# A change to a kernel

A Trainium2 kernel in raw Bass. Each change is traced through the code before it is run; then its result is given, and at the end why.

## The inputs

From the reference program:

~~~python
D_MODEL = 2048
BATCH = 1
SEQ = 256
DEPTH = 1
DEC_BATCH = 8
DEC_SEQ = 1
PAST_LEN = 2048
PAGE_SIZE = 128
D_MIX = D_MODEL
D_HGRN = D_MIX // 2
HGRN_DK = 128
HGRN_DV = 128
HGRN_HEADS = D_HGRN // HGRN_DV
D_FORGET = HGRN_HEADS * HGRN_DK
D_POOL = D_MIX - D_HGRN
POOL_WINDOWS = (2, 4, 8, 16)
N_POOL = len(POOL_WINDOWS)
D_PG = D_POOL // N_POOL
POOL_BUF = max(POOL_WINDOWS) - 1
D_IN = 2 * D_FORGET + 2 * D_HGRN + D_POOL
D_FF = -(-(8 * D_MODEL) // (3 * 256)) * 256
PLE_DIM = 256
CHUNK = 16
EPS = 1e-6
kernel_name = "hymba_hgrn2_multiscale_pool_decoder"
_drawn_inputs = setup_inputs
def setup_inputs(seed: int = 0) -> dict:
    key = jax.random.key(seed)
    ks = jax.random.split(key, 20)
    f32 = jnp.float32
    def nrm(k, shape, scale):
        return jax.random.normal(k, shape, f32) * scale
    def gain(k, shape):
        return 1.0 + 0.02 * jax.random.normal(k, shape, f32)
    return {
        'x_prompt': nrm(ks[0], (BATCH, SEQ, D_MODEL), 1.0),
        'x_sample': nrm(ks[1], (DEC_BATCH, DEC_SEQ, D_MODEL), 1.0),
        'state_hgrn': nrm(ks[2], (DEPTH, DEC_BATCH, HGRN_HEADS, HGRN_DK, HGRN_DV), 0.5),
        'state_pool': nrm(ks[3], (DEPTH, DEC_BATCH, POOL_BUF, D_POOL), 1.0),
        'p_prompt': nrm(ks[4], (DEPTH, BATCH, SEQ, PLE_DIM), 1.0),
        'p_sample': nrm(ks[5], (DEPTH, DEC_BATCH, DEC_SEQ, PLE_DIM), 1.0),
        'g_mix': gain(ks[6], (DEPTH, D_MODEL)),
        'w_in': nrm(ks[7], (DEPTH, D_MODEL, D_IN), D_MODEL ** -0.5),
        'lb_logits': nrm(ks[8], (DEPTH, D_FORGET), 0.5),
        'g_head': gain(ks[9], (DEPTH, HGRN_DV)),
        'w_pool': nrm(ks[10], (DEPTH, N_POOL, D_PG, D_PG), D_PG ** -0.5),
        'pool_scale': gain(ks[11], (DEPTH, D_POOL)),
        'w_out': nrm(ks[12], (DEPTH, D_MIX, D_MODEL), D_MIX ** -0.5),
        'g_ffn': gain(ks[13], (DEPTH, D_MODEL)),
        'w_gate_up': nrm(ks[14], (DEPTH, D_MODEL, 2 * D_FF), D_MODEL ** -0.5),
        'w_down': nrm(ks[15], (DEPTH, D_FF, D_MODEL), D_FF ** -0.5),
        'w_ple': nrm(ks[16], (DEPTH, PLE_DIM, D_MODEL), PLE_DIM ** -0.5),
        'g_ple': gain(ks[17], (DEPTH, D_MODEL)),
        'w_ple_gate': nrm(ks[18], (DEPTH, D_MODEL, D_MODEL), D_MODEL ** -0.5),
        'g_final': gain(ks[19], (D_MODEL,)),
    }
def setup_inputs(seed=0):
    import zlib
    import numpy as np
    out = dict(_drawn_inputs(seed))
    spreads = {}
    factors = {'g_head': 7.106, 'pool_scale': 5.444, 'g_ffn': 4.746, 'g_ple': 7.438, 'g_final': 2.91}
    for name, (base, spread) in spreads.items():
        noise = np.random.default_rng([zlib.crc32(name.encode()), seed]).standard_normal(out[name].shape)
        drawn = base * np.exp(spread * noise) if base else spread * noise
        out[name] = __import__('jax').numpy.asarray(drawn.astype(out[name].dtype))
    for name, factor in factors.items():
        out[name] = (out[name] * factor).astype(out[name].dtype)
    return out
~~~

## The kernel

This version passes the check below. Parts that the changes do not touch are left out, as marked.

~~~python
from contextlib import ExitStack
import numpy as np
import concourse.bass as bass
from concourse import mybir
ALU = mybir.AluOpType
ACT = mybir.ActivationFunctionType
F32 = mybir.dt.float32
F16 = mybir.dt.float16
U8 = mybir.dt.uint8
P = 128
D = 2048
KT = D // P
SEQ = 256
NSAMP = 8
TOK = SEQ + NSAMP
HEADS = 8
DK = 128
PAIRS = HEADS // 2
WINDOWS = (2, 4, 8, 16)
POOL_BUF = max(WINDOWS) - 1
PLE = 256
DFF = 5632
FT = DFF // P
EPS = 1e-6
LEVELS = 8
COLS = 512
BLOCK_KT = 2
TPG = COLS // P
RAW_SLOTS = 4
HL_SLOTS = 8
AHEAD = 4
WSCALE = 1024.0
NSCALE = 8.0
# ... lines 34 to 41 left out
VEC_AT = {}
for _name, _n in VEC_ROWS:
    VEC_AT[_name] = (sum(n for _, n in VEC_ROWS[:len(VEC_AT)]), _n)
NVEC = sum(n for _, n in VEC_ROWS)
class Stage:
    def __init__(self, prev, groups, bpg, closed=False, vstep=None, after_pad=False, dmas=1):
        self.dmas = dmas
        self.groups, self.bpg, self.closed, self.after_pad = groups, bpg, closed, after_pad
# ... lines 50 to 58 left out
        self.t_end = self.t0 + TPG * closings
# ... lines 60 to 84 left out
S_IN = Stage(None, 10, 8)
S_POOL = Stage(S_IN, 1, 2, closed=True)
S_OUT = Stage(S_POOL, 4, 8)
S_PLE = Stage(S_OUT, 1, 4, closed=True)
S_FFN = Stage(S_PLE, DFF // 256, 8, dmas=2)
S_DOWN = Stage(S_FFN, 4, FT // BLOCK_KT, vstep=24)
S_GATE = Stage(S_DOWN, 4, 8, after_pad=True)
# ... lines 92 to 121 left out
def drain_of(name):
    return JOBS[JOB[name]][1], drained_value(JOB[name])
def build(nc, io):
    with ExitStack() as ctx:
        def sb(name, shape, dt=F32):
            return ctx.enter_context(nc.sbuf_tensor(name, shape, dt))
        def sem(name):
            return ctx.enter_context(nc.semaphore(name))
# ... lines 130 to 137 left out
        n_hi = nrm[:, 0:KT * TOK // 2].bitcast(F16).rearrange("p (k t) -> p k t", t=TOK)
        n_lo = nrm[:, KT * TOK // 2:].bitcast(F16).rearrange("p (k t) -> p k t", t=TOK)
        m_hi = mix[:, 0:KT * TOK // 2].bitcast(F16).rearrange("p (k t) -> p k t", t=TOK)
        m_lo = mix[:, KT * TOK // 2:].bitcast(F16).rearrange("p (k t) -> p k t", t=TOK)
        x_tok = xe[:, 0:2 * D].rearrange("p (a d) -> p a d", a=2)
        x_smp = xe[0:NSAMP, 2 * D:3 * D]
        e_all = xe[:, 0:KT * TOK].rearrange("p (k t) -> p k t", t=TOK)
# ... lines 145 to 148 left out
        pd_all = u_all
# ... lines 150 to 152 left out
        xn_tok = big[:, 0:2 * D].rearrange("p (a d) -> p a d", a=2)
        xn_smp = big[0:NSAMP, 2 * D:3 * D]
        ple_tok = big[:, 3 * D:3 * D + 2 * PLE].rearrange("p (a d) -> p a d", a=2)
        ple_smp = big[0:NSAMP, 3 * D + 2 * PLE:3 * D + 3 * PLE]
        vec_rows = big[0:NVEC, 3 * D + 3 * PLE:3 * D + 3 * PLE + P]
        junk = big[:, 4 * D:5 * D]
# ... lines 159 to 162 left out
        pd_hi = nrm[:, 0:HEADS * TOK // 2].bitcast(F16).rearrange("p (k t) -> p k t", t=TOK)
        pd_lo = nrm[:, HEADS * TOK // 2:HEADS * TOK].bitcast(F16).rearrange("p (k t) -> p k t", t=TOK)
# ... lines 165 to 180 left out
        o_tok = sb("o_tok", [P, HEADS, 2, P])
        gate_t = sb("gate_t", [P, TPG, TOK])
        a32 = sb("a32", [P, 2, TOK])
        tg32 = sb("tg32", [P, 2, TOK])
        ident = sb("ident", [P, P])
        ones = sb("ones", [P, P])
# ... lines 187 to 191 left out
        vec = sb("vec", [P, NVEC])
        gm8 = sb("gm8", [P, KT])
        gf8 = sb("gf8", [P, KT])
        gh8 = sb("gh8", [P, 1])
        ps8 = sb("ps8", [P, 8])
        lbt = sb("lbt", [P, 4, 8])
        nomlb = sb("nomlb", [P, 8])
        ss = sb("ss", [P, 3])
        rs = sb("rs", [P, 3])
        rt = sb("rt", [P, HEADS * 2])
        ss_o = sb("ss_o", [P, HEADS, 2])
        rs_o = sb("rs_o", [P, HEADS, 2])
# ... lines 204 to 206 left out
        pt_hi = sb("pt_hi", [P, 2, TOK], F16)
        pt_lo = sb("pt_lo", [P, 2, TOK], F16)
        u_last = o_tok[0:POOL_BUF + NSAMP, 4:8].rearrange("p h a v -> p (h a v)")
        h_sq, h_ssq = a32[:, 0, :], a32[:, 1, :]
        rstd_bc = gate_t[:, TPG - 1, :]
        acc = ctx.enter_context(nc.psum_tensor("acc", [P, TPG, 512], F32))
        wrk = ctx.enter_context(nc.psum_tensor("wrk", [P, JOB_BANKS, 512], F32))
        landed = [sem(f"landed{s}") for s in range(RAW_SLOTS)]
        hi_done, lo_done, used = sem("hi_done"), sem("lo_done"), sem("used")
        acc_done, acc_free = sem("acc_done"), sem("acc_free")
# ... lines 217 to 223 stand in the diff
        const_ready = sem("const_ready")
        sq_ready, mean_ready, rstd_ready, xn_ready = sem("sq_ready"), sem("mean_ready"), sem("rstd_ready"), sem("xn_ready")
        n_hi_ready, n_ready = sem("n_hi_ready"), sem("n_ready")
        lev_ready, zero_ready, kmask_ready = sem("lev_ready"), sem("zero_ready"), sem("kmask_ready")
        sf_ready, sf_out = sem("sf_ready"), sem("sf_out")
        pool_ready, pd_hi_ready, pd_ready = sem("pool_ready"), sem("pd_hi_ready"), sem("pd_ready")
        mix_tmp, mix_hi, mix_ready = sem("mix_tmp"), sem("mix_hi"), sem("mix_ready")
        ut_ready = sem("ut_ready")
        chain = sem("chain")
# ... lines 233 to 239 stand in the diff
            return (a32, tg32)[k % 4 // 2][:, k % 2, :]
        def y_out(eng, k, scaled):
            name = f"yt_{k}"
            eng.wait_ge(job_done, job_value(name))
# ... lines 244 to 247 left out
        def wait_tile(eng, st, i, n, j=0):
            name, value = st.tile_done(i, n, j)
            eng.wait_ge(named[name], value)
        def rows(ap):
            return ap.rearrange("o (k p) n -> p (o k) n", p=P)
        w_in, w_out, w_ple, w_down, w_gate = (rows(io[n]) for n in ("w_in", "w_out", "w_ple", "w_down", "w_ple_gate"))
# ... lines 254 to 257 left out
        def _(sp):
            def load(st, i, j, src, first=False):
                if not first:
                    sp.wait_ge(lo_done, st.block(i, j) - st.raw_before(i, j) + 1)
                s = st.raw_slot(j)
                dst = raw[:, s, :]
                if st.dmas == 2:
                    dst = dst.rearrange("p (k s n) -> p k s n", k=BLOCK_KT, s=2)
                    for half in range(2):
                        sp.dma_start(dst[:, :, half, :], src[:, :, half, :]).then_inc(landed[s], 16)
                    return
                if len(src.shape) == 3:
                    dst = dst.rearrange("p (k n) -> p k n", k=src.shape[1])
                elif len(src.shape) == 4:
                    dst = dst.rearrange("p (g k n) -> p g k n", g=src.shape[1], k=src.shape[2])
# ... lines 273 to 282 stand in the diff
                for j in range(8):
                    load(S_IN, i, j, std(w_in)(i, j))
            for i in range(G_MAIN, S_IN.groups):
                for j in range(8):
# ... lines 287 to 295 stand in the diff
                for j in range(8):
                    load(S_FFN, i, j, gate_up(i, j))
            with sp.Fori(0, S_DOWN.groups) as i:
                for j in range(S_DOWN.bpg):
# ... lines 300 to 318 left out
        def _(pool):
            links = [0]
            def link(ins):
                links[0] += 1
                ins.then_inc(pool_chain, 1)
                pool.wait_ge(pool_chain, links[0])
# ... lines 325 to 330 stand in the diff
            pool.dma_start(io["new_pool_sample"][0, :, 0:POOL_BUF - 1, :], io["state_pool"][0, :, 1:POOL_BUF, :])\
                .then_inc(buf_stored, 16)
            def windows(gs):
                for g in gs:
                    w = WINDOWS[g]
                    u = u_all[:, 2 * g:2 * g + 2, 0:SEQ]
                    src, m, n = u, 1, 0
                    while m < w:
# ... lines 339 to 341 left out
                        src, m, n = dst, 2 * m, n + 1
# ... lines 343 to 348 left out
            for p in range(PAIRS):
                if p == 2:
                    pool.wait_ge(drained["act"], drain_of("ut_1")[1])
                    pool.dma_start(io["new_pool_prompt"][0, 0, :, :], u_last[0:POOL_BUF, :]).then_inc(buf_stored, 16)
                    pool.dma_start(io["new_pool_sample"][0, :, POOL_BUF - 1, :], u_last[POOL_BUF:, :]).then_inc(buf_stored, 16)
# ... lines 354 to 360 stand in the diff
                        k_mask, kv_smp[:, h % 2, :].unsqueeze(1).to_broadcast([4 * NSAMP, NSAMP, P]),
                        delta[:].unsqueeze(2).to_broadcast([4 * NSAMP, NSAMP, P]),
                        ALU.mult).then_inc(kmask_ready, 1)
                    if p >= 2 and h % 2 == 0:
                        pool.wait_ge(job_done, job_value("ut_1"))
# ... lines 366 to 378 left out
            for k in range(KT):
                if k >= 4:
                    pool.wait_ge(n_ready, k - 3)
                nc.gpsimd.tensor_tensor(ntmp(k), h_all[:, k, :], rstd_bc, ALU.mult).then_inc(xn_ready, 1)
            pool.wait_ge(esq_ready, 1)
            n = KT // 2
            while n:
                step = nc.gpsimd.tensor_tensor(e_sq[:, 0:n * TOK], e_sq[:, 0:n * TOK], e_sq[:, n * TOK:2 * n * TOK], ALU.add)
                if n > 1:
                    link(step)
# ... lines 389 to 394 stand in the diff
                act.wait_ge(landed[st.raw_slot(j)], 16 * st.landed(i, j))
                b = st.block(i, j)
                if not (isinstance(b, int) and b < HL_SLOTS):
                    act.wait_ge(used, b - st.hl_before(i, j) + 1)
                nc.scalar.activation(hi[:, st.hl_slot(j), :], raw[:, st.raw_slot(j), :], ACT.Copy,
                                     scale=WSCALE).then_inc(hi_done, 1)
# ... lines 401 to 404 left out
            def group(st, i, evac, nxt=None, between=None):
                for j in range(AHEAD, st.bpg):
                    split(st, i, j)
                    if between and j == AHEAD + 1:
                        between()
                if nxt is None:
                    for j in range(AHEAD):
                        split(st, i + 1, j)
                else:
                    for j in range(min(AHEAD, nxt.bpg)):
                        split(nxt, 0, j)
# ... lines 416 to 453 stand in the diff
            with act.Fori(4, G_MAIN) as i:
                group(S_IN, i, lambda: None)
            for p in range(PAIRS):
                i = G_MAIN + p
# ... lines 458 to 476 left out
                for h in range(2):
                    for a in range(2):
                        nc.scalar.activation(gate_t[:, 2 * h + a, 0:P], o_ps[:, h, a, :], ACT.Square,
                                             accum_out=ss_o[:, 2 * p + h, a:a + 1])
# ... lines 481 to 488 left out
                act.wait_ge(drained["act"], drain_of(f"sf_{p}")[1])
                act.dma_start(io["new_hgrn_prompt"][0, 0, 2 * p:2 * p + 2].rearrange("h d v -> d h v"), s_final[:])\
                    .then_inc(sf_out, 16)
                if p == 1:
                    for n in range(2):
                        wait_job(f"ut_{n}")
# ... lines 495 to 518 stand in the diff
                    .then_inc(mix_hi, 1)
            for k in range(KT // 2, KT):
                x_tile(k)
            with act.Fori(0, S_OUT.groups - 1) as i:
                group(S_OUT, i, lambda: None)
            group(S_OUT, S_OUT.groups - 1, lambda: None, S_PLE)
            act.wait_ge(acc_free, S_PLE.t0)
            for j in range(4):
                split(S_FFN, 0, j)
                for n in range(TPG):
# ... lines 529 to 545 stand in the diff
            group(S_DOWN, S_DOWN.groups - 1, lambda: None, S_GATE)
            group(S_GATE, 0, lambda: gates(S_GATE, 0, range(TPG), C_H))
            with act.Fori(1, S_GATE.groups - 1) as i:
                group(S_GATE, i, lambda: gates(S_GATE, i, range(TPG), C_H))
            last = S_GATE.groups - 1
# ... lines 551 to 557 stand in the diff
                y_out(act, k, lambda out, src, scale: nc.scalar.activation(out, src, ACT.Copy, scale=scale))
        @block.vector
        def _(dve):
            links = [0]
            stt, ts, tt = nc.vector.scalar_tensor_tensor, nc.vector.tensor_scalar, nc.vector.tensor_tensor
            def link(ins):
                if isinstance(ins, str):
                    dve.wait_ge(drained["dve"], drain_of(ins)[1])
                    return
                links[0] += 1
                ins.then_inc(chain, 1)
                dve.wait_ge(chain, links[0])
            def split(st, i, j):
                dve.wait_ge(hi_done, st.block(i, j) + 1)
                stt(lo[:, st.hl_slot(j), :], raw[:, st.raw_slot(j), :], WSCALE, hi[:, st.hl_slot(j), :],
                    ALU.mult, ALU.subtract).then_inc(lo_done, 1)
            def group(st, i, evac, nxt=None, between=None):
                later = [(st, i, j) for j in range(AHEAD, st.bpg)]
                later += [(st, i + 1, j) for j in range(AHEAD)] if nxt is None else \
                    [(nxt, 0, j) for j in range(min(AHEAD, nxt.bpg))]
                for n, s in enumerate(later):
                    split(*s)
                    if between:
                        between(n)
                evac()
            def wait_job(name):
                dve.wait_ge(job_done, job_value(name))
            def newton(r, v, tmp):
                link(stt(tmp, r, -0.5, r, ALU.mult, ALU.mult))
                link(tt(tmp, tmp, v, ALU.mult))
                return stt(r, tmp, 1.5, r, ALU.add, ALU.mult)
            def rstd_row(name, n):
                link(drain(ts(h_sq, bank(name)[:, 0:TOK], 1.0 / D, EPS, ALU.mult, ALU.add), name))
                nc.vector.reciprocal(rstd_bc, h_sq).then_inc(mean_ready, 1)
                dve.wait_ge(rstd_ready, n)
                return newton(rstd_bc, h_sq, tg32[:, 0, :])
            def drain(ins, name):
                ins.then_inc(drained["dve"], 1)
                return name
            def bank(name):
# ... lines 598 to 603 stand in the diff
            def v(name):
                at, n = VEC_AT[name]
                return vec[:, at:at + n]
# ... lines 607 to 625 stand in the diff
            link(tt(lbt[:, 2, :], lbt[:, 1, :], lbt[:, 2, :], ALU.mult))
# ... lines 627 to 638 stand in the diff
                drain(stt(pt_lo[:, k, :], bank(f"pt_{k}")[:, 0:TOK], NSCALE, pt_hi[:, k, :],
                          ALU.mult, ALU.subtract), f"pt_{k}")
            def one(x, i, n=0):
                return x[:, bass.ds(i * TPG + n, 1)]
            def tile_of(x, i, n):
                return one(x, i, n).rearrange("p a t -> p (a t)")
# ... lines 645 to 754 left out
            for p in range(PAIRS):
# ... lines 756 to 764 left out
                    else:
                        evac_copy(u_all, i, 6)
                group(S_IN, i, finish, S_POOL if i == 9 else None, lambda n: pair_step(p, n))
# ... lines 768 to 773 stand in the diff
                if p == 2:
                    wait_job("ut_1")
                    u_s = u_all[:, :, SEQ:TOK]
                    link(tt(sb_sum[:], sb_sum[:], u_s, ALU.add))
                    for g, w in enumerate(WINDOWS):
                        s = slice(2 * g, 2 * g + 2)
                        last = stt(u_all[:, s, SEQ:TOK], sb_sum[:, s, :], 1.0 / w, u_all[:, s, SEQ:TOK],
                                   ALU.mult, ALU.subtract)
                    last.then_inc(pd_ready, 1)
            dve.wait_ge(drained["dve"], drain_of(f"os_{PAIRS - 1}")[1])
            tt(o_sq[:], o_smp[:], o_smp[:], ALU.mult).then_inc(osq_ready, 1)
# ... lines 785 to 796 stand in the diff
                for a in range(2):
                    ts(o_tok[:, h, a, :], o_tok[:, h, a, :], rs_o[:, h, a:a + 1], None, ALU.mult).then_inc(xn_o, 1)
            dve.wait_ge(rstd_ready, 4)
            link(newton(o_sq[:], o_ms[:], sb_sum[:]))
            link(tt(o_smp[:], o_smp[:], o_sq[:], ALU.mult))
# ... lines 802 to 815 stand in the diff
                wait_job(name)
                stt(tmp, bank(name).rearrange("p (h t) -> p h t", h=2), gh8[:, 0:1],
                    sg_all[:, 2 * j:2 * j + 2, 0:SEQ], ALU.mult, ALU.mult).then_inc(mix_tmp, 1)
                dve.wait_ge(mix_tmp, j + 1)
                dve.wait_ge(mix_hi, 8 + j + 1)
                drain(tt(m_lo[:, 2 * j:2 * j + 2, 0:SEQ], tmp, m_hi[:, 2 * j:2 * j + 2, 0:SEQ], ALU.subtract), name)
# ... lines 822 to 824 left out
            def evac_out(i):
                for n in range(TPG):
                    wait_tile(dve, S_OUT, i, n)
                    h = tile_of(h_all, i, n)
                    stt(h, acc[:, n, 0:TOK], C_N, h, ALU.mult, ALU.add).then_inc(acc_free, 1)
                    dve.wait_ge(acc_free, S_OUT.tile(i, n) + 1)
                    tt(h_sq, h, h, ALU.mult).then_inc(out_chain, 1)
                    dve.wait_ge(out_chain, (i * TPG + n) * 2 + 1)
                    tt(h_ssq, h_ssq, h_sq, ALU.add).then_inc(out_chain, 1)
            with dve.Fori(0, S_OUT.groups - 1) as i:
# ... lines 835 to 845 stand in the diff
                for n in range(2):
                    dve.wait_ge(gate_ready, i * 2 + (24 + n + 1))
                    stt(tg32[:, n, :], acc[:, n, 0:TOK], C_FFN, gate_t[:, n, :], ALU.mult, ALU.mult).then_inc(acc_free, 1)
                dve.wait_ge(acc_free, S_FFN.tile(i, 2))
                for n in range(2):
                    wait_tile(dve, S_FFN, i, 2 + n)
# ... lines 852 to 854 left out
                ts(fh, a32[:], 1.0, None, ALU.mult).then_inc(ffn_chain, 1)
                dve.wait_ge(ffn_chain, i + 1)
                tt(ff_lo[:, bass.ds(i * 2, 2), :], a32[:], fh, ALU.subtract).then_inc(ff_ready, 1)
            dve.wait_ge(buf_stored, 16 * 3)
            with dve.Fori(0, S_FFN.groups - 1) as i:
                group(S_FFN, i, lambda: evac_ffn(i))
# ... lines 861 to 871 stand in the diff
                    wait_tile(dve, S_DOWN, i, n)
                    h, nh = tile_of(h_all, i, n), tile_of(n_hi, i, n)
                    stt(h, acc[:, n, 0:TOK], C_FF, h, ALU.mult, ALU.add).then_inc(acc_free, 1)
                    dve.wait_ge(acc_free, S_DOWN.tile(i, n) + 1)
                    ts(nh, h, HSCALE, None, ALU.mult).then_inc(down_chain, 1)
                    dve.wait_ge(down_chain, i * TPG + (n + 1))
                    stt(tile_of(n_lo, i, n), h, HSCALE, nh, ALU.mult, ALU.subtract).then_inc(n_ready, 1)
            with dve.Fori(0, S_DOWN.groups - 1) as i:
                group(S_DOWN, i, lambda: evac_down(i))
            last_down = S_DOWN.groups - 1
            group(S_DOWN, last_down, lambda: evac_down(last_down), S_GATE)
            def evac_gate(i):
# ... lines 884 to 897 stand in the diff
            for j in range(AHEAD, 8):
                split(S_GATE, last_gate, j)
            evac_gate(last_gate)
            dve.wait_ge(gate_chain, KT * 3)
# ... lines 902 to 914 left out
        def _(pe):
            mm = nc.tensor.matmul
            def stream(st, i, x_hi, x_lo, ready=None, layout=None):
                for j in range(st.bpg):
                    pe.wait_ge(lo_done, st.block(i, j) + 1)
                    if ready:
                        ready(j)
                    for n in range(TPG):
                        if j == 0 or st.closed:
                            t = st.tile(i, n, j)
                            if not (isinstance(t, int) and t < TPG):
                                pe.wait_ge(acc_free, t - (TPG - 1))
                        out = acc[:, n, 0:TOK]
                        for kk in range(BLOCK_KT):
                            at, kt = layout(j, n, kk) if layout else (kk * COLS + n * P, BLOCK_KT * j + kk)
                            wh = hi[:, st.hl_slot(j), at:at + P]
                            wl = lo[:, st.hl_slot(j), at:at + P]
                            first = kk == 0 and (j == 0 or st.closed)
                            final = kk == BLOCK_KT - 1 and (j == st.bpg - 1 or st.closed)
                            mm(out, wh, x_hi[:, kt, :], start=first, stop=False)
                            mm(out, wh, x_lo[:, kt, :], start=False, stop=False)
                            last = mm(out, wl, x_hi[:, kt, :], start=False, stop=final)
                        if n == TPG - 1:
                            last.then_inc(used, 1)
                        elif final:
                            last.then_inc(acc_done, 1)
            def job(name):
                n = JOB[name]
                if n >= JOB_BANKS:
                    pe.wait_ge(drained[JOBS[n - JOB_BANKS][1]], drained_value(n - JOB_BANKS))
                return wrk[:, n % JOB_BANKS, :]
            def tokens_to_features(out, src, smp, k):
# ... lines 947 to 963 stand in the diff
            out = job("sb")
            for k in range(8):
                last = mm(out[:, k * NSAMP:(k + 1) * NSAMP], buf_tok[:, k * P:(k + 1) * P], win_sel[:, k // 2, :],
                          start=True, stop=True)
            last.then_inc(job_done, 1)
            def sample_kv(p):
                pe.wait_ge(kv4_ready, 1)
                out = job(f"kv_{p}")[0:4 * NSAMP, 0:256].bitcast(F16)
                for n, src in enumerate((k4, k4, v4, v4)):
                    last = nc.tensor.transpose(out[:, n * P:(n + 1) * P],
                                               src[:, 2 * p + n % 2].rearrange("p a b -> p (a b)"), ident16[:])
                last.then_inc(job_done, 1)
            def prompt_v(p):
                out = job(f"vt_{p}")
                for n in range(4):
                    last = nc.tensor.transpose(out[:, n * P:(n + 1) * P],
# ... lines 980 to 1013 left out
            for p in range(PAIRS):
# ... lines 1015 to 1041 left out
                for h in range(2):
                    mm(out[:, h * P:(h + 1) * P], k_end_tok[:, h, 0, :], v_tok[:, h, 0, :], start=True, stop=False)
                    last = mm(out[:, h * P:(h + 1) * P], k_end_tok[:, h, 1, :], v_tok[:, h, 1, :], start=False, stop=True)
# ... lines 1045 to 1047 left out
                for h in range(2):
                    for b in range(NSAMP):
                        n = h * NSAMP + b
                        last = mm(out[:, n:n + 1], state[:, h, b, :], q_all[:, pair[h], SEQ + b:SEQ + b + 1],
                                  start=True, stop=True)
                last.then_inc(job_done, 1)
                if p == 1:
                    pe.wait_ge(acc_free, 8 * TPG)
                    for n in range(2):
                        out = job(f"ut_{n}")
                        for k in range(4):
# ... lines 1059 to 1092 stand in the diff
            pe.wait_ge(esum_ready, 1)
            mm(out[:, 0:TOK], ones[:], e_sq[:, 0:TOK], start=True, stop=True).then_inc(job_done, 1)
            with pe.Fori(0, S_DOWN.groups) as i:
                stream(S_DOWN, i, ff_hi, ff_lo, ready=lambda j: pe.wait_ge(ff_ready, j + 1))
            with pe.Fori(0, S_GATE.groups) as i:
                stream(S_GATE, i, n_hi, n_lo, ready=lambda j: pe.wait_ge(n_ready, KT + 2 * j + 2))
            out = job("ys")
            pe.wait_ge(gate_chain, KT * 3)
            for n in range(3):
                m = P if n < 2 else NSAMP
                last = mm(out[0:m, n:n + 1], h_ssq[:, n * P:n * P + m], ones[:, 0:1], start=True, stop=True)
# ... lines 1104 to 1136 left out
    arrays, io = {}, {}
# ... lines 1138 to 1140 left out
        io[name] = nc.dram_tensor(f"in_{name}_dram", a.shape, mybir.dt.from_np(a.dtype), kind="ExternalInput").ap()
    for name, shape in _OUTS:
        io[name] = nc.dram_tensor(f"out_{name}_dram", shape, F32, kind="ExternalOutput").ap()
# ... lines 1144 to 1146 left out
~~~

## The check

Each version is built for the chip and then run in the instruction-level simulator with its race detector on. The run must end, and the outputs must be finite and agree with the reference within bounds. A version can fail by a data race, a semaphore race, a deadlock, NaN or inf, wrong values, a read of memory that it has not written, or a refusal by the build. The simulator fills memory that was never written with NaN and refuses most reads of bytes that still belong to an earlier tile. The race detector takes semaphore waits and drains, with what follows from them, as order. Queue order serves between TensorE's matmuls and transposes, except in the row-tile case below; on another engine it does not order a compute instruction's write after an earlier compute instruction's read, whatever the distance. It also counts as data races, when nothing orders them, two engines on one PSUM bank and 32-partition quadrant, reads included; two matmuls from different row tiles of one tiling mode into one bank and quadrant; and two Pool instructions in which different Q7 cores both read or both write the same 16 partitions, the cores being counted from each operand's start partition. A wait on an engine's compute instruction covers its earlier compute instructions. Most reads of SBUF or PSUM bytes last written under another tensor's name are refused, padding included.

## Change 1, to the kernel above

~~~diff
--- before.py
+++ after.py
@@ -217,7 +217,8 @@
         gate_ready = sem("gate_ready")
         job_done = sem("job_done")
         drained = {"act": sem("drained_act"), "dve": sem("drained_dve")}
-        x_in, c_in, v_in, p_in, buf_in = sem("x_in"), sem("c_in"), sem("v_in"), sem("p_in"), sem("buf_in")
+        x_in = [sem("x_in0"), sem("x_in1"), sem("x_in_smp")]
+        id_in, c_in, v_in, p_in, buf_in = sem("id_in"), sem("c_in"), sem("v_in"), sem("p_in"), sem("buf_in")
         state_in = [sem("state_in0"), sem("state_in1")]
         state_out = [sem("state_out0"), sem("state_out1")]
         stored, buf_stored = sem("stored"), sem("buf_stored")
@@ -233,7 +234,8 @@
         pool_chain = sem("pool_chain")
         esq_ready, esum_ready = sem("esq_ready"), sem("esum_ready")
         out_chain, ffn_chain, down_chain, gate_chain = (sem(n) for n in ("out_chain", "ffn_chain", "down_chain", "gate_chain"))
-        osq_ready, kv4_ready, xn_bc, rs_final = sem("osq_ready"), sem("kv4_ready"), sem("xn_bc"), sem("rs_final")
+        e_rstd, e_ready, osq_ready, kv4_ready, xn_bc, rs_final = sem("e_rstd"), sem("e_ready"), sem("osq_ready"), sem("kv4_ready"), sem("xn_bc"), sem("rs_final")
+        rs0_ready, xn_act = sem("rs0_ready"), sem("xn_act")
         ff_ready, hg_ready, xn_o = sem("ff_ready"), sem("hg_ready"), sem("xn_o")
         named = {"used": used, "acc_done": acc_done}
         def ntmp(k):
@@ -273,10 +275,12 @@
                 sp.dma_start(dst, src).then_inc(landed[s], 16)
             def std(w):
                 return lambda i, j: w[:, 2 * j:2 * j + 2, bass.ds(i * COLS, COLS)]
+            def out_block(j):
+                return (j + 4) % 8
             def gate_up(i, j):
                 return w_gu[:, 2 * j:2 * j + 2, :, bass.ds(i * 256, 256)]
-            sp.dma_start(x_tok[:, 0, :], io["x_prompt"][0, 0:P, :]).then_inc(x_in, 16)
-            sp.dma_start(x_tok[:, 1, :], io["x_prompt"][0, P:SEQ, :]).then_inc(x_in, 16)
+            sp.dma_start(x_tok[:, 0, :], io["x_prompt"][0, 0:P, :]).then_inc(x_in[0], 16)
+            sp.dma_start(x_tok[:, 1, :], io["x_prompt"][0, P:SEQ, :]).then_inc(x_in[1], 16)
             for j in range(8):
                 load(S_IN, 0, j, std(w_in)(0, j), first=j < RAW_SLOTS)
             with sp.Fori(1, G_MAIN) as i:
@@ -287,9 +291,9 @@
                     load(S_IN, i, j, std(w_in)(G_COLS[i - G_MAIN], j))
             for j in range(2):
                 load(S_POOL, 0, j, w_pool[:, 2 * j:2 * j + 2, :, :])
-            with sp.Fori(0, S_OUT.groups) as i:
+            for i in range(S_OUT.groups):
                 for j in range(8):
-                    load(S_OUT, i, j, std(w_out)(i, j))
+                    load(S_OUT, i, j, std(w_out)(i, out_block(j)))
             for j in range(4):
                 load(S_PLE, 0, j, w_ple[:, :, j * COLS:(j + 1) * COLS])
             with sp.Fori(0, S_FFN.groups) as i:
@@ -325,6 +329,7 @@
             def load_state(h):
                 pool.dma_start(state[:, h % 2, :, :], io["state_hgrn"][0, :, h, :, :].rearrange("b d v -> d b v"))\
                     .then_inc(state_in[h % 2], 16)
+            pool.wait_ge(lo_done, 8)
             load_state(0)
             load_state(1)
             pool.dma_start(buf_tok, io["state_pool"][0].rearrange("b j c -> (b j) c")).then_inc(buf_in, 16)
@@ -354,7 +359,7 @@
                 for h in (2 * p, 2 * p + 1):
                     if h % 2 == 0:
                         pool.wait_ge(drained["dve"], drain_of(f"kv_{p}")[1])
-                        pool.wait_ge(c_in, 16 * 5)
+                        pool.wait_ge(c_in, 16 * 4)
                     if h:
                         pool.wait_ge(job_done, job_value(f"ou_{h - 1}_1"))
                     nc.gpsimd.tensor_tensor(
@@ -389,6 +394,10 @@
                 else:
                     step.then_inc(esum_ready, 1)
                 n //= 2
+            pool.wait_ge(e_rstd, 1)
+            for k in range(KT):
+                last = nc.gpsimd.tensor_tensor(e_all[:, k, :], e_all[:, k, :], rstd_bc, ALU.mult)
+            last.then_inc(e_ready, 1)
         @block.scalar
         def _(act):
             def split(st, i, j):
@@ -416,38 +425,38 @@
                 evac()
             def wait_job(name):
                 act.wait_ge(job_done, job_value(name))
-            act.dma_start(x_smp, io["x_sample"][:, 0, :]).then_inc(x_in, 16)
+            act.dma_start(x_smp, io["x_sample"][:, 0, :]).then_inc(x_in[2], 16)
+            act.dma_start(ident[:], io["c_ident"]).then_inc(id_in, 16)
             for name, n in VEC_ROWS:
                 at = VEC_AT[name][0]
                 src = io[name].rearrange("a (k p) -> (a k) p", p=P) if name != "g_final" else \
                     io[name].rearrange("(k p) -> k p", p=P)
                 act.dma_start(vec_rows[at:at + n, :], src).then_inc(v_in, 16)
-            act.dma_start(ident[:], io["c_ident"]).then_inc(c_in, 16)
             act.dma_start(masks_f, io["c_masks"]).then_inc(c_in, 16)
             act.dma_start(rcnt[:], io["c_rcnt"]).then_inc(c_in, 16)
             act.dma_start(win_sel[:], io["c_win"]).then_inc(c_in, 16)
             act.dma_start(delta[:], io["c_delta"]).then_inc(c_in, 16)
             act.dma_start(ple_tok, io["p_prompt"][0, 0].rearrange("(a p) d -> p a d", p=P)).then_inc(p_in, 16)
             act.dma_start(ple_smp, io["p_sample"][0, :, 0, :]).then_inc(p_in, 16)
-            act.wait_ge(x_in, 48)
             act.wait_ge(const_ready, 1)
-            for a in range(2):
-                if a:
-                    act.wait_ge(sq_ready, a)
-                nc.scalar.activation(junk, x_tok[:, a, :], ACT.Square, accum_out=ss[:, a:a + 1]).then_inc(sq_ready, 1)
-            act.wait_ge(sq_ready, 2)
-            nc.scalar.activation(junk[0:NSAMP, :], x_smp, ACT.Square, accum_out=ss[0:NSAMP, 2:3]).then_inc(sq_ready, 1)
+            for n, a in enumerate((2, 0, 1)):
+                act.wait_ge(x_in[a], 16)
+                if n:
+                    act.wait_ge(sq_ready, n)
+                m, src = (NSAMP, x_smp) if a == 2 else (P, x_tok[:, a, :])
+                nc.scalar.activation(junk[0:m, :], src, ACT.Square, accum_out=ss[0:m, a:a + 1]).then_inc(sq_ready, 1)
             act.wait_ge(mean_ready, 1)
             nc.scalar.activation(rs[:], rs[:], ACT.Sqrt).then_inc(rstd_ready, 1)
-            act.wait_ge(mean_ready, 2)
-            nc.scalar.activation(lbt[:, 1, :], lbt[:, 0, :], ACT.Exp).then_inc(rstd_ready, 1)
-            for j in range(AHEAD):
-                split(S_IN, 0, j)
+            act.wait_ge(rs0_ready, 1)
+            nc.scalar.activation(xn_tok[:, 1, :], x_tok[:, 1, :], ACT.Copy, scale=rs[:, 1:2]).then_inc(xn_act, 1)
             act.wait_ge(const_ready, 2)
             for k in range(KT):
+                if k % 4 == 0:
+                    split(S_IN, 0, k // 4)
                 wait_job(f"n1_{k}")
                 nc.scalar.activation(n_hi[:, k, :], wrk[:, JOB[f"n1_{k}"] % JOB_BANKS, 0:TOK], ACT.Copy,
                                      scale=gm8[:, k:k + 1]).then_inc(n_hi_ready, 1)
+            nc.scalar.activation(lbt[:, 1, :], lbt[:, 0, :], ACT.Exp).then_inc(rstd_ready, 1)
             group(S_IN, 0, lambda: gates(S_IN, 0, range(TPG), C_N))
             with act.Fori(1, 4) as i:
                 group(S_IN, i, lambda: gates(S_IN, i, range(TPG), C_N))
@@ -495,24 +504,24 @@
                         nc.scalar.activation(u_last[:, n * 512:(n + 1) * 512],
                                              wrk[0:POOL_BUF + NSAMP, JOB[f"ut_{n}"] % JOB_BANKS, :], ACT.Copy)\
                             .then_inc(drained["act"], 1)
+            act.wait_ge(mean_ready, 2)
+            nc.scalar.activation(rs_o[:], rs_o[:], ACT.Sqrt).then_inc(rstd_ready, 1)
+            for j in range(2):
+                for b in (2 * j, 2 * j + 1):
+                    split(S_OUT, 0, b)
+                for n in range(TPG):
+                    wait_tile(act, S_POOL, 0, n, j)
+                    k = TPG * j + n
+                    nc.scalar.activation(m_hi[:, 8 + k, :], acc[:, n, 0:TOK], ACT.Copy, scale=ps8[:, k:k + 1])\
+                        .then_inc(mix_hi, 1)
             act.wait_ge(mean_ready, 3)
-            nc.scalar.activation(rs_o[:], rs_o[:], ACT.Sqrt).then_inc(rstd_ready, 1)
-            act.wait_ge(mean_ready, 4)
             nc.scalar.activation(o_sq[:], o_sq[:], ACT.Sqrt).then_inc(rstd_ready, 1)
-            for j in range(AHEAD):
-                split(S_OUT, 0, j)
             def x_tile(k):
                 wait_job(f"xt_{k}")
                 nc.scalar.activation(h_all[:, k, :], wrk[:, JOB[f"xt_{k}"] % JOB_BANKS, 0:TOK], ACT.Copy)\
                     .then_inc(drained["act"], 1)
             for k in range(KT // 2):
                 x_tile(k)
-            for j in range(2):
-                for n in range(TPG):
-                    wait_tile(act, S_POOL, 0, n, j)
-                    k = TPG * j + n
-                    nc.scalar.activation(m_hi[:, 8 + k, :], acc[:, n, 0:TOK], ACT.Copy, scale=ps8[:, k:k + 1])\
-                        .then_inc(mix_hi, 1)
             for j in range(PAIRS):
                 act.wait_ge(mix_tmp, j + 1)
                 nc.scalar.activation(m_hi[:, 2 * j:2 * j + 2, 0:SEQ], (a32, tg32)[j % 2][:, :, 0:SEQ], ACT.Copy)\
@@ -529,17 +538,18 @@
                     wait_tile(act, S_PLE, 0, n, j)
                     nc.scalar.activation(e_all[:, TPG * j + n, :], acc[:, n, 0:TOK], ACT.Copy, scale=C_N)\
                         .then_inc(acc_free, 1)
-            act.wait_ge(mean_ready, 5)
-            nc.scalar.activation(rstd_bc, rstd_bc, ACT.Sqrt).then_inc(rstd_ready, 1)
-            for k in range(KT):
-                act.wait_ge(xn_ready, 3 + k + 1)
-                nc.scalar.activation(n_hi[:, k, :], ntmp(k), ACT.Copy, scale=gf8[:, k:k + 1]).then_inc(n_hi_ready, 1)
+                if j == 0:
+                    act.wait_ge(mean_ready, 4)
+                    nc.scalar.activation(rstd_bc, rstd_bc, ACT.Sqrt).then_inc(rstd_ready, 1)
+                for k in ((), range(0, 4), range(4, 8), range(8, KT))[j]:
+                    act.wait_ge(xn_ready, 2 + k + 1)
+                    nc.scalar.activation(n_hi[:, k, :], ntmp(k), ACT.Copy, scale=gf8[:, k:k + 1]).then_inc(n_hi_ready, 1)
             act.wait_ge(acc_free, S_PLE.t_end)
             nc.scalar.activation(e_sq, xe[:, 0:KT * TOK], ACT.Square).then_inc(esq_ready, 1)
             with act.Fori(0, S_FFN.groups - 1) as i:
                 group(S_FFN, i, lambda: gates(S_FFN, i, range(2), C_FFN))
             group(S_FFN, S_FFN.groups - 1, lambda: gates(S_FFN, S_FFN.groups - 1, range(2), C_FFN), S_DOWN)
-            act.wait_ge(mean_ready, 6)
+            act.wait_ge(mean_ready, 5)
             nc.scalar.activation(rstd_bc, rstd_bc, ACT.Sqrt).then_inc(rstd_ready, 1)
             with act.Fori(0, S_DOWN.groups - 1) as i:
                 group(S_DOWN, i, lambda: None)
@@ -551,7 +561,7 @@
             for j in range(AHEAD, 8):
                 split(S_GATE, last, j)
             gates(S_GATE, last, range(TPG), C_H)
-            act.wait_ge(mean_ready, 7)
+            act.wait_ge(mean_ready, 6)
             nc.scalar.activation(rs[:], rs[:], ACT.Sqrt).then_inc(rstd_ready, 1)
             act.wait_ge(rs_final, 1)
             for k in range(1, KT, 2):
@@ -598,6 +608,16 @@
                 return wrk[:, JOB[name] % JOB_BANKS, :]
             nc.vector.memset(ones[:], 1.0)
             nc.vector.memset(ss[:], 1.0).then_inc(const_ready, 1)
+            dve.wait_ge(sq_ready, 3)
+            link(ts(ss[:], ss[:], 1.0 / D, EPS, ALU.mult, ALU.add))
+            nc.vector.reciprocal(rs[:], ss[:]).then_inc(mean_ready, 1)
+            dve.wait_ge(rstd_ready, 1)
+            newton(rs[:], ss[:], rt[:, 0:3]).then_inc(rs0_ready, 1)
+            dve.wait_ge(rs0_ready, 1)
+            dve.wait_ge(x_in[2], 16)
+            dve.wait_ge(x_in[0], 16)
+            ts(xn_smp, x_smp, rs[0:NSAMP, 2:3], None, ALU.mult).then_inc(xn_ready, 1)
+            ts(xn_tok[:, 0, :], x_tok[:, 0, :], rs[:, 0:1], None, ALU.mult).then_inc(xn_ready, 1)
             wait_job("vec")
             drain(nc.vector.tensor_copy(vec[:], bank("vec")[:, 0:NVEC]), "vec")
             dve.wait_ge(drained["dve"], 1)
@@ -607,19 +627,17 @@
             ts(gf8[:], v("g_ffn"), NSCALE, None, ALU.mult)
             ts(gh8[:], v("g_head"), NSCALE, None, ALU.mult)
             ts(ps8[:], v("pool_scale"), NSCALE * C_N, None, ALU.mult)
-            ts(gm8[:], v("g_mix"), NSCALE, None, ALU.mult).then_inc(const_ready, 1)
-            dve.wait_ge(sq_ready, 3)
-            link(ts(ss[:], ss[:], 1.0 / D, EPS, ALU.mult, ALU.add))
-            nc.vector.reciprocal(rs[:], ss[:]).then_inc(mean_ready, 1)
-            tt(lbt[:, 0, :], v("lb_logits"), v("lb_logits"), ALU.subtract).then_inc(mean_ready, 1)
-            dve.wait_ge(rstd_ready, 1)
-            link(newton(rs[:], ss[:], rt[:, 0:3]))
-            dve.wait_ge(x_in, 48)
-            ts(xn_tok[:, 0, :], x_tok[:, 0, :], rs[:, 0:1], None, ALU.mult).then_inc(xn_ready, 1)
-            ts(xn_tok[:, 1, :], x_tok[:, 1, :], rs[:, 1:2], None, ALU.mult).then_inc(xn_ready, 1)
-            ts(xn_smp, x_smp, rs[0:NSAMP, 2:3], None, ALU.mult).then_inc(xn_ready, 1)
+            link(ts(gm8[:], v("g_mix"), NSCALE, None, ALU.mult))
+            tt(lbt[:, 0, :], v("lb_logits"), v("lb_logits"), ALU.subtract).then_inc(const_ready, 1)
+            dve.wait_ge(const_ready, 2)
+            for k in range(KT):
+                if k % 4 == 0:
+                    split(S_IN, 0, k // 4)
+                dve.wait_ge(n_hi_ready, k + 1)
+                drain(stt(n_lo[:, k, :], bank(f"n1_{k}")[:, 0:TOK], gm8[:, k:k + 1], n_hi[:, k, :],
+                          ALU.mult, ALU.subtract), f"n1_{k}")
             dve.wait_ge(rstd_ready, 2)
-            dve.wait_ge(c_in, 80)
+            dve.wait_ge(c_in, 64)
             nc.vector.tensor_copy(ident16[:], ident[:])
             link(nc.vector.tensor_copy(masks[:], masks_f))
             link(nc.vector.reciprocal(lbt[:, 2, :], lbt[:, 1, :]))
@@ -627,12 +645,6 @@
             link(tt(lbt[:, 0, :], lbt[:, 2, :], lbt[:, 2, :], ALU.subtract))
             link(ts(lbt[:, 3, :], lbt[:, 0, :], -1.0, 1.0, ALU.mult, ALU.add))
             ts(nomlb[:], lbt[:, 3, :], -1.0, None, ALU.mult)
-            for j in range(AHEAD):
-                split(S_IN, 0, j)
-            for k in range(KT):
-                dve.wait_ge(n_hi_ready, k + 1)
-                drain(stt(n_lo[:, k, :], bank(f"n1_{k}")[:, 0:TOK], gm8[:, k:k + 1], n_hi[:, k, :],
-                          ALU.mult, ALU.subtract), f"n1_{k}")
             for k in range(2):
                 wait_job(f"pt_{k}")
                 link(ts(pt_hi[:, k, :], bank(f"pt_{k}")[:, 0:TOK], NSCALE, None, ALU.mult))
@@ -768,6 +780,9 @@
                 take_scores(p, LEVELS - 2)
                 take_scores(p, LEVELS - 1)
                 head_states(2 * p + 1)
+                if p == PAIRS - 1:
+                    dve.wait_ge(pd_hi_ready, 1)
+                    stt(pd_lo, pd_all, NSCALE, pd_hi, ALU.mult, ALU.subtract).then_inc(pd_ready, 1)
                 wait_job(f"os_{p}")
                 drain(nc.vector.tensor_copy(o_smp[:, 2 * p:2 * p + 2, :],
                                             bank(f"os_{p}")[:, 0:16].rearrange("p (h b) -> p h b", h=2)), f"os_{p}")
@@ -785,12 +800,18 @@
             dve.wait_ge(drained["act"], drain_of(f"o_{PAIRS - 1}")[1])
             link(ts(ss_o[:], ss_o[:], 1.0 / P, EPS, ALU.mult, ALU.add))
             nc.vector.reciprocal(rs_o[:], ss_o[:]).then_inc(mean_ready, 1)
+            for j in range(2):
+                for b in (2 * j, 2 * j + 1):
+                    split(S_OUT, 0, b)
+                for n in range(TPG):
+                    k = TPG * j + n
+                    dve.wait_ge(mix_hi, k + 1)
+                    stt(m_lo[:, 8 + k, :], acc[:, n, 0:TOK], ps8[:, k:k + 1], m_hi[:, 8 + k, :],
+                        ALU.mult, ALU.subtract).then_inc(acc_free, 1)
             wait_job("oss")
             link(drain(ts(o_ms[:], bank("oss")[:, 0:64].rearrange("p (h b) -> p h b", b=NSAMP), 1.0 / P, EPS,
                           ALU.mult, ALU.add), "oss"))
             nc.vector.reciprocal(o_sq[:], o_ms[:]).then_inc(mean_ready, 1)
-            dve.wait_ge(pd_hi_ready, 1)
-            stt(pd_lo, pd_all, NSCALE, pd_hi, ALU.mult, ALU.subtract).then_inc(pd_ready, 1)
             dve.wait_ge(rstd_ready, 3)
             link(newton(rs_o[:], ss_o[:], rt[:].rearrange("p (h a) -> p h a", a=2)))
             for h in range(HEADS):
@@ -802,14 +823,6 @@
             link(stt(o_smp[:], o_smp[:], gh8[:, 0:1], sg_all[:, :, SEQ:TOK], ALU.mult, ALU.mult))
             link(nc.vector.tensor_copy(m_hi[:, 0:HEADS, SEQ:TOK], o_smp[:]))
             tt(m_lo[:, 0:HEADS, SEQ:TOK], o_smp[:], m_hi[:, 0:HEADS, SEQ:TOK], ALU.subtract).then_inc(mix_ready, 1)
-            for j in range(AHEAD):
-                split(S_OUT, 0, j)
-            for j in range(2):
-                for n in range(TPG):
-                    k = TPG * j + n
-                    dve.wait_ge(mix_hi, k + 1)
-                    stt(m_lo[:, 8 + k, :], acc[:, n, 0:TOK], ps8[:, k:k + 1], m_hi[:, 8 + k, :],
-                        ALU.mult, ALU.subtract).then_inc(acc_free, 1)
             for j in range(PAIRS):
                 name = f"ot_{j}"
                 tmp = (a32, tg32)[j % 2][:, :, 0:SEQ]
@@ -835,11 +848,11 @@
                 group(S_OUT, i, lambda: evac_out(i))
             last_out = S_OUT.groups - 1
             group(S_OUT, last_out, lambda: evac_out(last_out), S_PLE)
-            for j in range(4):
-                split(S_FFN, 0, j)
             wait_job("hs")
             rstd_row("hs", 5).then_inc(xn_bc, 1)
             for k in range(KT):
+                if k % 4 == 0:
+                    split(S_FFN, 0, k // 4)
                 dve.wait_ge(n_hi_ready, KT + k + 1)
                 stt(n_lo[:, k, :], ntmp(k), gf8[:, k:k + 1], n_hi[:, k, :], ALU.mult, ALU.subtract).then_inc(n_ready, 1)
             def evac_ffn(i):
@@ -861,11 +874,8 @@
             group(S_FFN, S_FFN.groups - 1, lambda: evac_ffn(S_FFN.groups - 1), S_DOWN)
             dve.wait_ge(ff_ready, S_FFN.groups)
             wait_job("es")
-            link(rstd_row("es", 6))
-            gp = VEC_AT["g_ple"][0]
-            for k in range(KT):
-                last = stt(e_all[:, k, :], e_all[:, k, :], vec[:, gp + k:gp + k + 1], rstd_bc, ALU.mult, ALU.mult)
-            link(last)
+            rstd_row("es", 6).then_inc(e_rstd, 1)
+            dve.wait_ge(e_rstd, 1)
             nc.vector.memset(h_ssq, 0.0)
             def evac_down(i):
                 for n in range(TPG):
@@ -884,14 +894,17 @@
                 for n in range(TPG):
                     dve.wait_ge(gate_ready, i * TPG + (68 + n + 1))
                     h = tile_of(h_all, i, n)
-                    tt(tg32[:, 0, :], gate_t[:, n, :], tile_of(e_all, i, n), ALU.mult).then_inc(acc_free, 1)
+                    stt(tg32[:, 0, :], gate_t[:, n, :], one(g_ple, i, n), tile_of(e_all, i, n),
+                        ALU.mult, ALU.mult).then_inc(acc_free, 1)
                     dve.wait_ge(acc_free, S_GATE.tile(i, n) + 1)
                     tt(h, h, tg32[:, 0, :], ALU.add).then_inc(gate_chain, 1)
                     dve.wait_ge(gate_chain, (i * TPG + n) * 3 + 1)
                     tt(h_sq, h, h, ALU.mult).then_inc(gate_chain, 1)
                     dve.wait_ge(gate_chain, (i * TPG + n) * 3 + 2)
                     tt(h_ssq, h_ssq, h_sq, ALU.add).then_inc(gate_chain, 1)
-            group(S_GATE, 0, lambda: evac_gate(0))
+            at, n = VEC_AT["g_ple"]
+            g_ple = vec[:, at:at + n]
+            group(S_GATE, 0, lambda: (dve.wait_ge(e_ready, 1), evac_gate(0)))
             with dve.Fori(1, S_GATE.groups - 1) as i:
                 group(S_GATE, i, lambda: evac_gate(i))
             last_gate = S_GATE.groups - 1
@@ -947,17 +960,21 @@
                 for a in range(2):
                     nc.tensor.transpose(out[:, a * P:(a + 1) * P], src[:, a, k * P:(k + 1) * P], ident[:])
                 return nc.tensor.transpose(out[:, SEQ:TOK], smp[:, k * P:(k + 1) * P], ident[0:NSAMP, 0:NSAMP])
-            pe.wait_ge(c_in, 80)
+            pe.wait_ge(id_in, 16)
             pe.wait_ge(v_in, 16 * len(VEC_ROWS))
             nc.tensor.transpose(job("vec")[:, 0:NVEC], vec_rows, ident[0:NVEC, 0:NVEC]).then_inc(job_done, 1)
-            pe.wait_ge(xn_ready, 3)
-            for k in range(KT):
-                tokens_to_features(job(f"n1_{k}"), xn_tok, xn_smp, k).then_inc(job_done, 1)
-            pe.wait_ge(p_in, 32)
-            for k in range(2):
-                tokens_to_features(job(f"pt_{k}"), ple_tok, ple_smp, k).then_inc(job_done, 1)
-            pe.wait_ge(drained["dve"], drain_of(f"n1_{KT - 1}")[1])
-            stream(S_IN, 0, n_hi, n_lo)
+            pe.wait_ge(xn_ready, 2)
+            pe.wait_ge(xn_act, 1)
+            def first_jobs(j):
+                if j < 4:
+                    for k in range(4 * j, 4 * j + 4):
+                        tokens_to_features(job(f"n1_{k}"), xn_tok, xn_smp, k).then_inc(job_done, 1)
+                if j == 3:
+                    pe.wait_ge(p_in, 32)
+                    for k in range(2):
+                        tokens_to_features(job(f"pt_{k}"), ple_tok, ple_smp, k).then_inc(job_done, 1)
+                pe.wait_ge(drained["dve"], drain_of(f"n1_{2 * j + 1}")[1])
+            stream(S_IN, 0, n_hi, n_lo, ready=first_jobs)
             with pe.Fori(1, G_MAIN) as i:
                 stream(S_IN, i, n_hi, n_lo)
             pe.wait_ge(buf_in, 16)
@@ -1059,34 +1076,41 @@
                             last = nc.tensor.transpose(out[0:POOL_BUF + NSAMP, k * P:(k + 1) * P],
                                                        u_all[:, 4 * n + k, SEQ - POOL_BUF:TOK], ident[:])
                         last.then_inc(job_done, 1)
+            pe.wait_ge(pd_ready, 2)
+            stream(S_POOL, 0, pd_hi, pd_lo,
+                   layout=lambda j, n, kk: ((n // 2 * 2 + kk) * 256 + n % 2 * P, 2 * (2 * j + n // 2) + kk))
             out = job("oss")
             pe.wait_ge(osq_ready, 1)
             mm(out[:, 0:64], ones[:], o_sq[:].rearrange("p h b -> p (h b)"), start=True, stop=True).then_inc(job_done, 1)
             for k in range(KT // 2):
                 tokens_to_features(job(f"xt_{k}"), x_tok, x_smp, k).then_inc(job_done, 1)
-            pe.wait_ge(pd_ready, 2)
-            stream(S_POOL, 0, pd_hi, pd_lo,
-                   layout=lambda j, n, kk: ((n // 2 * 2 + kk) * 256 + n % 2 * P, 2 * (2 * j + n // 2) + kk))
-            for j in range(PAIRS):
-                out = job(f"ot_{j}")
-                pe.wait_ge(xn_o, 4 * (j + 1))
-                for n in range(4):
-                    last = nc.tensor.transpose(out[:, n * P:(n + 1) * P], o_tok[:, 2 * j + n // 2, n % 2, :], ident[:])
-                last.then_inc(job_done, 1)
-            for k in range(KT // 2, KT):
-                tokens_to_features(job(f"xt_{k}"), x_tok, x_smp, k).then_inc(job_done, 1)
-            def mix_wait(j):
+            def out_jobs(j):
                 if j == 0:
+                    pe.wait_ge(acc_free, S_POOL.t_end)
+                if j in (1, 2):
+                    for q in (2 * j - 2, 2 * j - 1):
+                        out = job(f"ot_{q}")
+                        pe.wait_ge(xn_o, 4 * (q + 1))
+                        for n in range(4):
+                            last = nc.tensor.transpose(out[:, n * P:(n + 1) * P], o_tok[:, 2 * q + n // 2, n % 2, :], ident[:])
+                        last.then_inc(job_done, 1)
+                if j in (3, 4):
+                    for k in range(4 * j - 4, 4 * j):
+                        tokens_to_features(job(f"xt_{k}"), x_tok, x_smp, k).then_inc(job_done, 1)
+                if j == 4:
                     pe.wait_ge(drained["dve"], drain_of(f"ot_{PAIRS - 1}")[1])
                     pe.wait_ge(mix_ready, 1)
-                if j >= 4:
-                    pe.wait_ge(acc_free, S_POOL.t_end)
-            with pe.Fori(0, S_OUT.groups) as i:
-                stream(S_OUT, i, m_hi, m_lo, ready=mix_wait)
-            stream(S_PLE, 0, pt_hi, pt_lo, layout=lambda j, n, kk: (kk * COLS + n * P, kk))
-            out = job("hs")
-            pe.wait_ge(out_chain, 2 * KT)
-            mm(out[:, 0:TOK], ones[:], h_ssq, start=True, stop=True).then_inc(job_done, 1)
+            def out_layout(j, n, kk):
+                return kk * COLS + n * P, BLOCK_KT * ((j + 4) % 8) + kk
+            stream(S_OUT, 0, m_hi, m_lo, ready=out_jobs, layout=out_layout)
+            with pe.Fori(1, S_OUT.groups) as i:
+                stream(S_OUT, i, m_hi, m_lo, layout=out_layout)
+            def sum_h(j):
+                if j == 1:
+                    out = job("hs")
+                    pe.wait_ge(out_chain, 2 * KT)
+                    mm(out[:, 0:TOK], ones[:], h_ssq, start=True, stop=True).then_inc(job_done, 1)
+            stream(S_PLE, 0, pt_hi, pt_lo, ready=sum_h, layout=lambda j, n, kk: (kk * COLS + n * P, kk))
             with pe.Fori(0, S_FFN.groups) as i:
                 stream(S_FFN, i, n_hi, n_lo, ready=lambda j: pe.wait_ge(n_ready, 2 * j + 2))
             out = job("es")
~~~

### Trace

1. The diff, hunk by hunk.
- Semaphores: `x_in` becomes three; `id_in`, `e_rstd`, `e_ready`, `rs0_ready` and `xn_act` are new.
- sp: x loads signal `x_in[0]` and `x_in[1]`; the S_OUT load loop is unrolled and takes block `(j + 4) % 8`.
- Pool: `lo_done` 8 before the state loads; `c_in` is 16*4; a new multiply of `e_all` by `rstd_bc`.
- Act start: ident on `id_in`; sample squares first; `xn_tok[:, 1, :]` is made here; S_IN splits 0..3 sit inside the n1 loop; Exp comes after it.
- Act middle: S_OUT splits 0..3 and the pool tiles come before the `o_sq` Sqrt; `mean_ready` thresholds drop by one.
- Act later: S_PLE tiles interleave with `n_hi`.
- DVE: the matching moves; `pd_lo` goes into pair 3; `g_ple` goes into the gate evacuation.
- PE: n1/pt jobs in `first_jobs`; S_POOL before `oss`; ot/xt jobs in `out_jobs`; S_OUT layout rotated; `hs` inside S_PLE.

2. Start, x and rs. Act squares wait for `x_in[2]`, `x_in[0]`, `x_in[1]` in turn, and `sq_ready` reaches 3. DVE takes the reciprocal into `rs` (`mean_ready` 1), act takes the Sqrt (`rstd_ready` 1), and newton raises `rs0_ready` to 1. Both readers of `rs` wait on that: DVE by `dve.wait_ge(rs0_ready, 1)`, act by `act.wait_ge(rs0_ready, 1)`. PE needs `xn_ready` 2 and `xn_act` 1, so all three parts of xn are covered.

3. Constants. PE now waits only for `id_in` and `v_in` at first. Does `ident16`'s copy on DVE see ident? DVE has waited for job `vec`, which PE issued after `id_in` 16. `c_in` now counts four DMAs, and 64 is the full count. `win_sel` is read by PE at `sb`, after S_IN blocks whose `lo_done` DVE raises past `dve.wait_ge(c_in, 64)`. Ordered.

4. `lbt` and `gm8`. The `lbt[:, 0, :]` subtract carries `const_ready` 2, and act's wait for 2 stands before both the `gm8` reads and Exp. The order of `rstd_ready` stays 1 rs, 2 Exp, 3 rs_o, 4 o_sq, 5 hs, 6 es. `mean_ready` is 1 rs, 2 rs_o, 3 o_sq, 4 hs, 5 es, 6 final, and the act thresholds 1 to 6 match.

5. S_IN group 0: can the interleave lock?
- j = 0: PE waits for `lo_done` 1. Act splits block 0 at k = 0 before `wait_job("n1_0")`, and DVE does the same. PE then issues n1_0..3 and waits for the drain of n1_1.
- j = 1: block 1 is split at k = 4, which needs n1_0..3 done; they were issued at j = 0.
- j = 3: block 3 is split at k = 12, which needs n1_8..11, issued at j = 2. n1_12..15 and pt_0, pt_1 follow.
- j = 4: block 4 comes from act `group(S_IN, 0, ...)`, after n1_15, which PE issued at j = 3. No job is left for j = 4.
In this stream every job is issued before the block that act splits behind it. It runs through. Drain waits n1_{2j+1} match the kt pair 2j, 2j+1; at j = 7 that is n1_15.

6. Pool's `lo_done` 8 needs S_IN block 7 split, which comes from DVE group 0. PE's need for `buf_in` comes after that group, so the printed lines show no cycle. The opening of the Pool block is partly unseen.

7. `pd_lo` in pair 3. It overwrites part of `nrm`, read by S_IN group 9; DVE's `finish` for that group precedes it. The writer of `pd_hi` is left out. `pd_ready` reaches 2 with the increment at p == 2, so PE's S_POOL wait is met.

8. S_POOL and the first half of S_OUT. Act splits S_OUT blocks 0,1, then evacuates tiles 0..3 to `m_hi[8..11]`; it then splits 2,3 and does tiles 4..7. DVE mirrors this and raises `acc_free` for each tile. Could a split wait for a slot held by S_POOL block 1? The previous order split all four before any pool evacuation and ran to the end, so those slots do not depend on it. S_OUT j = 0 waits for `acc_free` S_POOL.t_end, which covers m rows 8..15. Weight block `(j+4)%8` on sp and kt `2*((j+4)%8)+kk` on PE agree: j = 0 gives rows 8,9, j = 4 gives 0,1, j = 7 gives 6,7.

9. Jobs inside S_OUT group 0, by hand. AHEAD = 4, so only blocks 0..3 are split before act's mix section.
- j = 1: `lo_done` for block 1 is met; ot_0, ot_1 are issued after `xn_o` 8. DVE reaches those after `oss` and `rstd_ready` 3, and act reaches that Sqrt first.
- j = 2: block 2 met; ot_2, ot_3 issued after `xn_o` 16.
- j = 3: block 3 met; `range(4 * 3 - 4, 12)` issues xt_8..xt_11. xt_11 needs the bank of ot_3, which DVE drains once act has raised `mix_hi` to 12.
- j = 4: `stream` runs `pe.wait_ge(lo_done, st.block(i, j) + 1)` before `ready(j)`. Only `ready(4)` issues xt_12..xt_15.
Question: who splits S_OUT block 4? Act does in `group(S_OUT, i, lambda: None)`, whose first line is `for j in range(AHEAD, st.bpg)`. That stands after `for k in range(KT // 2, KT): x_tile(k)`, and x_tile(12) begins with `wait_job("xt_12")`. DVE's split of block 4 waits for `hi_done` of that block.

10. The cycle follows. PE waits for `lo_done` of S_OUT block 4; DVE waits for `hi_done` of block 4; act waits for `job_done` of xt_12; PE issues xt_12 only past its own wait. Does another increment fill it? `hi_done` comes only from act's splits, one per block, and act has made exactly blocks 0..3 of this stage. `lo_done` comes only from DVE's splits. Act's section between `mix_hi` and the S_OUT loop is fully printed and holds no split. In the old PE order all of xt_8..15 stood before the S_OUT stream, so this cycle did not exist.

11. Remaining places, briefly. `hs` at S_PLE j = 1 waits for `out_chain` 2*KT, which comes from S_OUT evacuation; PLE blocks 0..3 are split by `group(..., S_PLE)`, so that wait is met. `xn_ready` counts 2 + k + 1, matching two DVE increments. The Pool multiply of `e_all` waits for `e_rstd`, and DVE's gate evacuation waits for `e_ready`. All of these lie beyond the stall.

12. Weighing. The cycle of step 10 depends on no timing: it closes on every schedule in the first S_OUT group. No earlier race or unwritten read appears in the printed lines. The forecast is a hang, with PE at block 4 of S_OUT, DVE at its `hi_done` and act at xt_12.

Verdict before the run: it deadlocks (chance of passing: 3 in 100).

### Result

The version deadlocked.

~~~text
DeadlockException: Deadlock detected!
simulate(): machine quiescent with 22 timeline(s) still parked — deadlock:
  core 0 I-1349: parked on SemWait { wait: SyncWait { sync_type: semaphore, id: 110, ant_name: Some("job_done"), wait_mode: sem_ge_imm, wait_value: Some(116), wait_reg: None }, receive_overhead_ns: 8 }
  core 0 I-222: parked on SemWait { wait: SyncWait { sync_type: semaphore, id: 105, ant_name: Some("lo_done"), wait_mode: sem_ge_imm, wait_value: Some(87), wait_reg: None }, receive_overhead_ns: 0 }
  core 0 I-3157: parked on SemWait { wait: SyncWait { sync_type: semaphore, id: 111, ant_name: Some("drained_act"), wait_mode: sem_ge_imm, wait_value: Some(38), wait_reg: None }, receive_overhead_ns: 7 }
  core 0 I-6211: parked on SemWait { wait: SyncWait { sync_type: semaphore, id: 105, ant_name: Some("lo_done"), wait_mode: sem_ge_imm, wait_value: Some(87), wait_reg: None }, receive_overhead_ns: 12 }
  core 0 I-805: parked on SemWait { wait: SyncWait { sync_type: semaphore, id: 158, ant_name: Some("xn_bc"), wait_mode: sem_ge_imm, wait_value: Some(1), wait_reg: None }, receive_overhead_ns: 35 }
[cut]
~~~

## Trying a fix

Step 10 holds: the `lo_done` 87 wait is S_OUT block 4 (82 + 4 + 1), and `job_done` 116 is likely `xt_12`. The patch issues `xt_12`..`xt_15` at j = 3. Separately, act's `gate_t` write over `rstd_bc` needs Pool's `e_ready`.

~~~diff
--- before.py
+++ after.py
@@ -555,5 +555,5 @@
                 group(S_DOWN, i, lambda: None)
             group(S_DOWN, S_DOWN.groups - 1, lambda: None, S_GATE)
-            group(S_GATE, 0, lambda: gates(S_GATE, 0, range(TPG), C_H))
+            group(S_GATE, 0, lambda: (act.wait_ge(e_ready, 1), gates(S_GATE, 0, range(TPG), C_H)))
             with act.Fori(1, S_GATE.groups - 1) as i:
                 group(S_GATE, i, lambda: gates(S_GATE, i, range(TPG), C_H))
@@ -1095,6 +1095,6 @@
                             last = nc.tensor.transpose(out[:, n * P:(n + 1) * P], o_tok[:, 2 * q + n // 2, n % 2, :], ident[:])
                         last.then_inc(job_done, 1)
-                if j in (3, 4):
-                    for k in range(4 * j - 4, 4 * j):
+                if j == 3:
+                    for k in range(KT // 2, KT):
                         tokens_to_features(job(f"xt_{k}"), x_tok, x_smp, k).then_inc(job_done, 1)
                 if j == 4:
~~~

All eight xt jobs now precede the wait for block 4 and keep their order, so act can drain them and split that block. Their bank waits need only the ot drains and act's earlier xt drains, none of which needs block 4. The added `e_ready` wait orders Pool's read of `rstd_bc` before act overwrites it; Pool needs only `e_rstd`, so no cycle forms. A fault in code the stalled run never reached remains possible. Chance of passing: 85 in 100.

The patched version passed the check.

The pass confirms that issuing `xt_12` to `xt_15` at j = 3 cures the stall. That this single run also needed the `e_ready` wait is not shown, since neither hunk ran alone; its reason rests partly on the unprinted body of `gates`. The patch gives up having four of the jobs one block later, and it holds act's first S_GATE gates until Pool's multiply ends. The patched version was not run on a chip.

## Why change 1 failed

The rule comes from the code: an engine waiting on a semaphore does not reach its later instructions, and `stream` places the block's wait before `ready(j)`. Before the change, all xt jobs were issued ahead of the S_OUT stream, so act could finish its tiles and split block 4. A chip would hang too, because no increment can arrive.

For the second hunk, two engines on the same bytes need a wait between them when one of them writes. `rstd_bc` is `gate_t[:, TPG - 1, :]`. Before the change DVE read it for `e_all`, ahead of the S_DOWN evacuations that raise `n_ready`, for which PE waits before S_GATE. The end of Pool's new read is signalled by `e_ready`, on which only DVE waited, in its own evacuation.

The trace in hindsight. Steps 9 and 10 decided it: PE waits for block 4, and act waits for xt_12 before splitting that block. The result settles that stall.

Step 10's "DVE waits for `hi_done` of block 4" and step 12's "DVE at its `hi_done`" are likely false. No shown wait is on `hi_done`; DVE's is likely `drained_act` 38, one stop earlier, in lines left out. The cycle still runs through DVE, which alone raises `lo_done`, but act holds DVE at either wait, so the stall is the same.

Step 9's bank of ot_3 rests on the unprinted job order, and step 8's slot question was closed by precedent.

Step 11 omits that Pool's `e_all` multiply reads `rstd_bc`, which act's first S_GATE gates may write with no printed wait between. That is a likely race beyond the stall. The patched version adds the wait, so its pass does not show whether the race was there.

To carry over. When jobs are moved into a per-block callback that runs after the block's own wait, check that no other engine needs those jobs before it produces that block. Here the last safe callback was that of the last block already split ahead.
